# A change to a kernel

A Trainium2 kernel in Tile. Each change is traced through the code before it is run; then its result is given, and at the end why.

## The inputs

From the reference program:

~~~python
D_MODEL = 1024
BATCH = 1
SEQ = 1024
DEPTH = 2
DEC_BATCH = 8
DEC_SEQ = 8
PAST_LEN = 2048
PAGE_SIZE = 128
N_AB_LAYERS = (DEPTH + 1) // 2
N_C_LAYERS = DEPTH // 2
H_A = 4
DK_A = 64
DV_A = 128
RET_CHUNK = 128
H_B = 8
DH_B = 64
SWA_PAIRS = ((128, 1), (512, 4), (2048, 16))
SWA_MAX_WINDOW = 2048
S5_GROUP = 16
S5_GROUPS = D_MODEL // S5_GROUP
S5_STATE = 64
D_FF = -(-8 * D_MODEL // (3 * 256)) * 256
AB_WIDTHS = (H_A * DK_A, H_A * DK_A, H_A * DV_A, H_A * DV_A, H_B * DH_B, H_B * DH_B, H_B * DH_B)
AB_IN_WIDTH = sum(AB_WIDTHS)
AB_SPLITS = tuple(int(c) for c in np.cumsum(AB_WIDTHS)[:-1])
AB_MIX_WIDTH = H_A * DV_A + H_B * DH_B
EPS = 1e-6
NEG_INF = -1e30
kernel_name = "retnet_longnet_s5_hybrid_step"
~~~

The reference program's inputs, by name, type and shape:

~~~text
x_prompt: float32 [1, 1024, 1024]
x_sample: float32 [8, 8, 1024]
state_ret: float32 [1, 8, 4, 64, 128]
state_swa_k: float32 [1, 8, 2048, 8, 64]
state_swa_v: float32 [1, 8, 2048, 8, 64]
state_ssm_re: float32 [1, 8, 64, 64]
state_ssm_im: float32 [1, 8, 64, 64]
norm_mix: float32 [2, 1024]
norm_ffn: float32 [2, 1024]
norm_final: float32 [1024]
w_in_ab: float32 [1, 1024, 3072]
ret_gn: float32 [1, 512]
w_out_ab: float32 [1, 1024, 1024]
ssm_lam_re: float32 [1, 64, 64]
ssm_lam_im: float32 [1, 64, 64]
ssm_log_step: float32 [1, 64]
ssm_b_re: float32 [1, 64, 64, 16]
ssm_b_im: float32 [1, 64, 64, 16]
ssm_c_re: float32 [1, 64, 16, 64]
ssm_c_im: float32 [1, 64, 16, 64]
ssm_d: float32 [1, 1024]
w_glu: float32 [1, 1024, 2048]
w_ffn_in: float32 [2, 1024, 5632]
w_ffn_out: float32 [2, 2816, 1024]
~~~

## The kernel

This version passes the check below. Parts that the changes do not touch are left out, as marked.

~~~python
import math
from contextlib import ExitStack
import numpy as np
import concourse.bass as bass
import concourse.tile as tile
from concourse import mybir
from concourse._compat import with_exitstack
F32 = mybir.dt.float32
F32R = mybir.dt.float32r
I32 = mybir.dt.int32
AF = mybir.ActivationFunctionType
OP = mybir.AluOpType
PSUM = bass.MemoryType.PSUM
D = 1024
NP = 1024
NS = 64
NT = NP + NS
CH = 364
T = 3 * CH
TP = 1152
FF = 2816
NF = FF // 128
KT = D // 128
EPS = 1e-6
SLOPES = [2.0 ** -(h + 1) for h in range(8)]
def tables():
# ... lines 27 to 41 left out
    out["c_decs"] = (np.where(ok[:, None, :], np.exp(np.maximum(rs, 0)[:, None, :] * lg[None, :, None]), 0.0) / 8.0).reshape(64, 256)
    out["c_qds"] = np.exp((t + 1)[None, None, :] * lg.reshape(2, 2).T[hp][:, :, None]).reshape(128, 128)
    out["c_kds"] = (np.exp((7 - t)[:, None, None] * lg[None, None, :]) / 8.0 * (b[:, None, None] == np.arange(8)[None, :, None])).reshape(64, 32)
    out["c_g8"] = np.exp(8 * lg.reshape(2, 2).T[hp])
    def negbias(slope, dl):
        m = (dl <= 128).astype(np.int64) + ((dl % 4 == 0) & (dl <= 512)) + ((dl % 16 == 0) & (dl <= 2048))
        m = np.where(dl >= 0, m, 0)
        return np.where(m > 0, slope * dl - np.log(np.maximum(m, 1)), 1e30)
    dl = (7 * 128 + i)[:, None] - np.arange(1024)[None, :]
    out["c_bias"] = np.stack([negbias(s, dl) for s in SLOPES]).reshape(1024, 1024)
    pos = np.concatenate([np.arange(96)[:, None].repeat(8, 1).ravel() * 16 + np.tile(np.arange(8), 96), 1536 + np.arange(512)])
    sb = np.zeros((8, 128, 1344))
    for h in range(8):
        r = (h // 2) * 32 + (h % 2) * 8
        for tt in range(8):
            sb[:, r + tt, :1280] = negbias(SLOPES[h], 2048 + tt - pos)[None]
            d2 = negbias(SLOPES[h], tt - t)
# ... lines 59 to 64 stand in the diff
@with_exitstack
def step_kernel(ctx: ExitStack, tc, I, O, dbg=None, upto=99):
    nc = tc.nc
    V, S, G, PE, SP = nc.vector, nc.scalar, nc.gpsimd, nc.tensor, nc.sync
    f32 = lambda ap: ap.bitcast(F32)
    c3 = lambda ap: ap.rearrange("p (c n) -> p c n", c=3)
    def dump(name, ap):
        if dbg and name in dbg:
            SP.dma_start(dbg[name], ap)
    cst = ctx.enter_context(tc.tile_pool(name="cst", bufs=1))
    ident = cst.tile([128, 128], F32, name="ident")
    SP.dma_start(ident, I["c_ident"])
    gains = {}
    for nm, src in (("mix0", I["norm_mix"][0]), ("mix1", I["norm_mix"][1]), ("ffn0", I["norm_ffn"][0]), ("ffn1", I["norm_ffn"][1])):
        g = cst.tile([128, KT], F32, name="g_" + nm)
        SP.dma_start(g, src.rearrange("(k p) -> p k", p=128), allow_slow_non_contiguous=True)
        gains[nm] = g
    ones = cst.tile([128, 1], F32, name="ones")
# ... lines 83 to 90 left out
        V.tensor_tensor(lo, raw, f32(hi), op=OP.subtract)
        return hi, lo
    def split_a(src, hi, lo, eng=None):
        S.activation(hi, src, AF.Copy)
        (eng or V).tensor_tensor(lo, src, f32(hi), op=OP.subtract)
# ... lines 96 to 104 left out
        V.tensor_tensor(q, r, r, op=OP.mult)
        V.tensor_tensor(q, q, v, op=OP.mult)
        V.tensor_scalar(q, q, -0.5, 1.5, op0=OP.mult, op1=OP.add)
        o = pool.tile([128, n], F32, name="rs_o", bufs=1)
        V.tensor_tensor(o, r, q, op=OP.mult)
        return o
    def bcast_rows(rt, ps, dst):
        for j in range(3):
            for i in range(j * 4, min(9, j * 4 + 4)):
                n = min(128, T - i * 128)
                o = (i % 4) * 128
                PE.matmul(ps[j][:, o:o + n], lhsT=rt[:, i:i + 1].to_broadcast([128, 128]), rhs=ident[:, :n], start=True, stop=True)
            w = min(512, T - j * 512)
            S.activation(dst[:, j * 512:j * 512 + w], ps[j][:, :w], AF.Copy)
    def mm_fm(ps, wv, K, ah, al):
        hi, lo = wv
        n = K * 3
        j = 0
        for k in range(K):
            for w, a in ((hi, ah), (hi, al), (lo, ah)):
                for c in range(3):
                    PE.matmul(ps[:, c, :CH], lhsT=w(k), rhs=a(k, c), start=j == 0, stop=j == n - 1)
                j += 1
    va_d = tc.dram_tile([128, 9, 512], F32, name="va_d")
    vb_d = tc.dram_tile([128, 8, 512], F32, name="vb_d")
# ... lines 130 to 138 stand in the diff
    phA = ExitStack()
    hA = phA.enter_context(tc.tile_pool(name="hA", bufs=1))
    h_hi = hA.tile([128, KT, T], F32R, name="h_hi")
    h_lo = hA.tile([128, KT, T], F32R, name="h_lo")
    rt = hA.tile([128, 9], F32, name="rt")
    rb = hA.tile([128, T], F32, name="rbA")
    vbs = hA.tile([NS, 512], F32, name="vbs")
    wA = phA.enter_context(tc.tile_pool(name="wA", bufs=2))
    psA = phA.enter_context(tc.tile_pool(name="psA", bufs=2, space=PSUM))
    evA = phA.enter_context(tc.tile_pool(name="evA", bufs=2))
    def ch_tile():
        return psA.tile([128, 512], F32, name="ch", bufs=3)
    def unit_A(src, k):
        raw = wA.tile([128, 1024], F32, name="raw", bufs=2)
        SP.dma_start(raw.rearrange("p (k c) -> p k c", k=k), src.rearrange("(k p) c -> p k c", p=128))
        return [u.rearrange("p (k c) -> p k c", k=k) for u in split_w(wA, raw, "a", 2)]
    def v_tile(us, i, put):
        n = 128 if i < 8 else NS
        tk = slice(i * 128, i * 128 + n)
        pv = ch_tile()
# ... lines 159 to 167 left out
    def proj_v(c0, put):
        us = v_units(c0)
# ... lines 170 to 189 left out
    with tc.tile_pool(name="xt", bufs=2) as xp:
        def norm_tile(i):
# ... lines 192 to 202 left out
            for kk in range(2):
                ks = slice(kk * 4, kk * 4 + 4)
                pt = psA.tile([128, 4, 128], F32, name="tr")
# ... lines 206 to 217 left out
        us = v_units(2560)
# ... lines 219 to 223 left out
    bcast_rows(rt, [ch_tile() for _ in range(3)], rb)
    def proj(c0, dst, scale=1.0):
        wh, wl = unit_A(w_in[:, c0:c0 + 128], 8)
        for c in range(3):
            cs = slice(c * CH, (c + 1) * CH)
            pb = ch_tile()
# ... lines 230 to 259 left out
    for s in range(2):
        hs = slice(s * 64, s * 64 + 64)
        V.tensor_copy(qs[hs, :, :, s * 8:s * 8 + 8], q_b[hs, :, NP:NT].rearrange("p m (b t) -> p m b t", b=8))
    def sample_attention(b):
# ... lines 264 to 276 left out
        for g0, g1 in ((0, 4), (4, 8), (8, 10)):
            kt = sp.tile([128, 4, 512], F32, name="kt", bufs=1)
            w = (g1 - g0) * 128
            ps_ = psA.tile([128, 512], F32, name="sc")
            for a in range(g0, g1):
                kn = load(0, a)
                vt.append(load(1, a))
                pt = psA.tile([128, 4, 128], F32, name="tr")
# ... lines 285 to 303 left out
        S.activation(t, t, AF.Exp, scale=-1.0, bias=mn, accum_out=den)
# ... lines 305 to 307 left out
        for g0, g1 in ((0, 4), (4, 8), (8, 11)):
            pt = psA.tile([128, 4, 128], F32, name="tr")
# ... lines 310 to 325 left out
        V.tensor_scalar(oS, po, rd, None, op0=OP.mult)
        pt = psA.tile([128, 4, 128], F32, name="tr")
        PE.transpose(pt[:, 0], oS, ident)
        tk = slice(b * 8, b * 8 + 8)
        pr = pt[:, 0].rearrange("p (m q) -> p m q", m=4)
        for s in range(2):
            hs = slice(s * 64, s * 64 + 64)
# ... lines 333 to 364 left out
    mixp = phB.enter_context(tc.tile_pool(name="mix", bufs=1))
    m_hi = mixp.tile([128, KT, T], F32R, name="m_hi")
    m_lo = mixp.tile([128, KT, T], F32R, name="m_lo")
    zpad = mixp.tile([128, KT, 4], F32, name="zpad")
# ... lines 369 to 373 left out
    psB = phB1.enter_context(tc.tile_pool(name="psB", bufs=2, space=PSUM))
    sp = phB1.enter_context(tc.tile_pool(name="swa", bufs=2))
    rp = phB1.enter_context(tc.tile_pool(name="ret", bufs=2))
# ... lines 377 to 394 left out
    def ret_tile(nm="rx"):
# ... lines 396 to 405 left out
    def pad_q(q, n, qdt):
        for s in range(2):
            hs = slice(s * 64, s * 64 + 64)
            S.activation(qz[hs, s::2, :n], q[hs], AF.Copy)
            V.tensor_tensor(qsz[hs, s::2, :n], q[hs], qdt[hs], op=OP.mult)
    def groupnorm_out(po, n, c0, ga):
# ... lines 412 to 426 left out
        on = rp.tile([128, 4, 128], F32, name="on")
        for h in range(4):
            V.tensor_scalar(on[:n, h], po[:n, h], mv[:n, h, 0:1], rs[:n, h:h + 1], op0=OP.subtract, op1=OP.mult)
        pt = ret_tile()
# ... lines 431 to 434 left out
    def ret_chunk(c):
# ... lines 436 to 445 left out
        sm = rp.tile([128, 4, 128], F32, name="sm", bufs=1)
        V.tensor_tensor(sm, pss, dec, op=OP.mult)
# ... lines 448 to 453 left out
        for h in range(4):
            hs = slice((h % 2) * 64, (h % 2) * 64 + 64)
            PE.matmul(pst[hs, h // 2], lhsT=kt[:, h], rhs=va[:, h * 128:(h + 1) * 128], start=True, stop=True)
        for h in range(4):
            hs = slice((h % 2) * 64, (h % 2) * 64 + 64)
            V.scalar_tensor_tensor(st[hs, h], st[hs, h], g128[hs, h // 2:h // 2 + 1], pst[hs, h // 2], op0=OP.mult, op1=OP.add)
        groupnorm_out(po, 128, c * 128, ga)
    def ret_samples():
# ... lines 462 to 471 left out
        sm = rp.tile([128, 4, 128], F32, name="sm", bufs=1)
# ... lines 473 to 489 left out
        for b in range(8):
# ... lines 491 to 493 left out
            for h in range(4):
                hs = slice((h % 2) * 64, (h % 2) * 64 + 64)
# ... lines 496 to 506 left out
    def swa_unit(hp, i):
# ... lines 508 to 515 left out
        for s in range(2):
            hs = slice(s * 64, s * 64 + 64)
            S.activation(qz[hs, s], q_b[hs, hp, tk], AF.Copy)
        po = psB.tile([128, 128], F32, name="po")
        for s in range(2):
# ... lines 521 to 536 left out
            for j in range(0, n, 512):
                w = min(512, n - j)
                pt = psB.tile([128, 512], F32, name="tr")
# ... lines 540 to 562 left out
    xP = ctx.enter_context(tc.tile_pool(name="xP", bufs=1, side="right"))
    x = xP.tile([128, KT, T], F32, name="x")
    for k in range(KT):
        SP.dma_start(x[:, k], x_d[:, k])
    ssq = xP.tile([128, TP], F32, name="ssq")
    V.memset(ssq[:, T:], 0.0)
    s5c = xP.tile([128, 5, 64], F32, name="s5c")
    wP = ctx.enter_context(tc.tile_pool(name="wP", bufs=2, side="right"))
    wUx = ctx.enter_context(ExitStack())
    wU = wUx.enter_context(tc.tile_pool(name="wU", bufs=2, side="right"))
    def w_raw(src):
        raw = wP.tile([128, 2048], F32, name="raw")
        SP.dma_start(raw.rearrange("p (k c) -> p k c", k=8), src.rearrange("(k p) c -> p k c", p=128))
        return raw.rearrange("p (k c) -> p k c", k=8)
    def w_unit(raw, j):
        hi = wU.tile([128, 8, 128], F32R, name="wh_i")
        lo = wU.tile([128, 8, 128], F32R, name="wl_i")
        r = raw[:, :, j * 128:(j + 1) * 128]
# ... lines 581 to 586 stand in the diff
        else:
            sq = pool.tile([128, T], F32, name=tag, bufs=1)
# ... lines 589 to 600 stand in the diff
    sc_f = tc.dram_tile([128, 64, 2], F32, name="sc_f")
    fin_cs = xP.tile([64, 2, 64], F32, name="fin_cs")
    TWO_PI = 2.0 * math.pi
    C1, C2 = 6.28125, 0.0019350051879882812
    C3 = TWO_PI - C1 - C2
    MAGIC = 12582912.0
    def s5_prep1(pq):
        nn = [0]
# ... lines 609 to 611 left out
        def reduce_angle(t, k):
            V.tensor_scalar(k, t, 1.0 / TWO_PI, MAGIC, op0=OP.mult, op1=OP.add)
            V.tensor_scalar(k, k, MAGIC, None, op0=OP.subtract)
            for c in (C1, C2, C3):
                V.scalar_tensor_tensor(t, k, -c, t, op0=OP.mult, op1=OP.add)
# ... lines 617 to 643 left out
        V.tensor_scalar(xr, lre, dt, None, op0=OP.mult)
        V.tensor_scalar(th, lim, dt, None, op0=OP.mult)
        exp_acc(mag, xr)
        t1, t2, kk = tl([64, 64]), tl([64, 64]), tl([64, 64])
# ... lines 648 to 668 left out
        V.tensor_tensor(t1, lre, lre, op=OP.mult)
        V.tensor_tensor(t2, lim, lim, op=OP.mult)
        V.tensor_tensor(den, t1, t2, op=OP.add)
        V.reciprocal(den, den)
        V.tensor_tensor(t1, am1, lre, op=OP.mult)
        V.tensor_tensor(t2, ai, lim, op=OP.mult)
        V.tensor_tensor(t1, t1, t2, op=OP.add)
        V.tensor_tensor(ex[:, 0], t1, den, op=OP.mult)
        V.tensor_tensor(t1, ai, lre, op=OP.mult)
        V.tensor_tensor(t2, am1, lim, op=OP.mult)
        V.tensor_tensor(t1, t1, t2, op=OP.subtract)
        V.tensor_tensor(ex[:, 1], t1, den, op=OP.mult)
        V.tensor_tensor(t1, mag, mag, op=OP.mult)
        V.tensor_tensor(t1, t1, t1, op=OP.mult)
        V.tensor_tensor(ex[:, 2], t1, t1, op=OP.mult)
        V.tensor_scalar(ex[:, 3], th, 8.0, None, op0=OP.mult)
        reduce_angle(ex[:, 3], kk)
        V.tensor_scalar(t1, ex[:, 3], 16.0, None, op0=OP.mult)
        reduce_angle(t1, kk)
        V.tensor_scalar(t1, t1, 8.0, None, op0=OP.mult)
        reduce_angle(t1, kk)
        cos_sin(fin_cs[:, 0], fin_cs[:, 1], t1)
        yield
        sgn = tl([128, 1])
        SP.dma_start(sgn, I["c_sgn"])
        tb = tl([128, 22, 64])
# ... lines 695 to 701 stand in the diff
                V.tensor_copy(dup, srcs[i0 + i][:, None, :].to_broadcast([64, 2, 64]))
                PE.transpose(pt[:, i], dup.rearrange("g a n -> g (a n)"), ident[:64, :64])
            V.tensor_copy(tb[:, i0:i0 + m], pt[:, :m])
            yield
        arT, aiT = tb[:, 0:9], tb[:, 9:18]
        at = tl([128, 64, 6, 9])
        pm = lambda t: t.rearrange("p j g -> p g j")
        V.tensor_copy(at[:, :, 0], pm(arT))
# ... lines 710 to 716 left out
        G.dma_start(sc_a, at)
        V.tensor_copy(s5c[:, 0], tb[:, 20])
        V.tensor_copy(s5c[:, 1], at[:, :, 0, 8])
        V.tensor_copy(s5c[:, 2], at[:, :, 3, 8])
        ft = tl([128, 64, 2])
# ... lines 722 to 726 left out
        G.iota(io, pattern=[[1, 16]], base=0, channel_multiplier=0, allow_small_or_imprecise_dtypes=True)
# ... lines 728 to 730 left out
        for g0 in range(0, 64, 16):
# ... lines 732 to 741 left out
    def s5_prep2(es, after):
# ... lines 743 to 746 left out
        def loads(hd):
            gs = slice(hd * 2, hd * 2 + 2)
# ... lines 749 to 755 left out
            for a, b_ in (("ssm_b_re", "ssm_b_im"), ("ssm_b_im", "ssm_b_re")):
                t = p.tile([128, 2, 16], F32, name="B%d" % len(B), bufs=2)
                SP.dma_start(t[:64], I[a][0, gs].rearrange("g n p -> n g p"))
                SP.dma_start(t[64:], I[b_][0, gs].rearrange("g n p -> n g p"))
                B.append(t)
            Cs = p.tile([32, 3, 64], F32, name="Cs")
            for i, a in ((0, "ssm_c_re"), (1, "ssm_c_im"), (2, "ssm_c_re")):
                SP.dma_start(Cs[:, i], I[a][0, gs].rearrange("g p n -> (g p) n"))
# ... lines 764 to 770 stand in the diff
            V.tensor_copy(Cc.rearrange("n a g p -> n a (g p)"), pc)
            ld[hd] += (Cc,)
        u1 = p.tile([128, 2, 144], F32, name="u1")
        u2 = p.tile([128, 2, 144], F32, name="u2")
        def combine(tA, out, m1, tab1, m2, tab2, j0, j1, op):
            n = j1 - j0
            w = n * 16
            for u, m, tab in ((u1, m1, tab1), (u2, m2, tab2)):
                for g in range(2):
                    G.tensor_tensor(u[:, g, :w].rearrange("p (j q) -> p j q", q=16),
                                    m[:, g, None, :].to_broadcast([128, n, 16]),
                                    tA[:, g, tab, j0:j1, None].to_broadcast([128, n, 16]), op=OP.mult)
            G.tensor_tensor(out, u1[:, :, :w], u2[:, :, :w], op=op)
        def matrices(hd):
            tA, tF, tE, B, Cs, Cc = ld[hd]
            gs = slice(hd * 2, hd * 2 + 2)
            bc = lambda t: t[:, :, None].to_broadcast([128, 2, 16])
            fr, nf = bc(tF[:, :, 0]), bc(tF[:, :, 1])
            Bp = p.tile([128, 2, 2, 16], F32, name="Bp", bufs=2)
            tt = p.tile([128, 2, 2, 16], F32, name="tt")
# ... lines 791 to 800 left out
            combine(tA, Ox, Cc[:, 0], 2, Cc[:, 1], 1, 0, 9, OP.subtract)
            SP.dma_start(sc_all[:, gs, 128:256], Ox[:, :, 16:])
# ... lines 803 to 805 left out
            for g in range(2):
                c1, s1 = (tE[:, g, None, o:o + 16].to_broadcast([128, 8, 16]) for o in (0, 16))
                c2, s2 = (tE[:, g, o:o + 8, None].to_broadcast([128, 8, 16]) for o in (32, 41))
                v1 = u1[:, 0, :128].rearrange("p (a b) -> p a b", a=8)
                v2 = u2[:, 0, :128].rearrange("p (a b) -> p a b", a=8)
                for o, x1, x2, y1, y2, op in ((0, c1, c2, s1, s2, OP.subtract), (129, s1, c2, c1, s2, OP.add)):
                    G.tensor_tensor(v1, x1, x2, op=OP.mult)
                    G.tensor_tensor(v2, y1, y2, op=OP.mult)
                    G.tensor_tensor(Ex[:, g, o:o + 128].rearrange("p (a b) -> p a b", a=8), v1, v2, op=op)
            V.tensor_copy(Ex[:, :, 128:129], tE[:, :, 40:41])
            V.tensor_copy(Ex[:, :, 257:258], tE[:, :, 49:50])
            SP.dma_start(sc_all[:, gs, 256:514], Ex)
            yield
# ... lines 819 to 831 stand in the diff
            V.memset(Px[:, :, :112], 0.0)
            S.activation(Px[:, :, 112:], pp[:16], AF.Copy)
            dg = p.tile([16, 2, 16], F32, name="dg")
            V.tensor_tensor(dg, ident[:16, None, :16].to_broadcast([16, 2, 16]), d16[:, gs, None].to_broadcast([16, 2, 16]), op=OP.mult)
            V.tensor_tensor(Px[:, :, 112:128], Px[:, :, 112:128], dg, op=OP.add)
            SP.dma_start(sc_p[:, gs], Px)
        loads(0)
        yield
# ... lines 840 to 842 left out
                loads(hd + 1)
            yield from matrices(hd)
            if hd < 31:
                turn_c(hd + 1)
            if hd:
                turn(hd - 1)
            yield
        yield
# ... lines 851 to 860 stand in the diff
            raw = w_raw(I["w_out_ab"][0][:, mp * 256:(mp + 1) * 256])
            for j in range(2):
                m = mp * 2 + j
                wv = w_unit(raw, j)
                pb = psC.tile([128, 3, 512], F32, name="big")
                mm_fm(pb, wv, KT, lambda k, c: m_hi[:, k, c * CH:(c + 1) * CH], lambda k, c: m_lo[:, k, c * CH:(c + 1) * CH])
                V.tensor_tensor(c3(x[:, m]), pb[:, :, :CH], c3(x[:, m]), op=OP.add)
                square(tC, m)
                for _ in range(3):
                    next(pgen, None)
        for _ in pgen:
            pass
    phB.close()
# ... lines 874 to 1087 stand in the diff
    def caches(es, after):
        p = es.enter_context(tc.tile_pool(name="zero", bufs=1))
        yield
        z = p.tile([128, 512], F32, name="zero")
        V.memset(z, 0.0)
        for i in range(8):
            for nm in ("swa_k_prompt", "swa_v_prompt"):
                G.dma_start(O[nm][0, 0, i * 128:(i + 1) * 128].rearrange("p h d -> p (h d)"), z)
        yield
        for b in range(8):
            for nm in ("k", "v"):
                with tc.issue_after(after[0].ins):
# ... lines 1100 to 1112 stand in the diff
            ss = p.tile([128, 1], F32, name="ss")
            S.activation(jk[:n], pt[:n], AF.Square, accum_out=ss[:n])
            if n < 128:
                V.memset(ss[n:], 0.0)
            r = rstd_from(p, ss)
            y = p.tile([128, D], F32, name="y")
            V.scalar_tensor_tensor(y[:n], pt[:n], r[:n], gf[:n], op0=OP.mult, op1=OP.mult)
            if i < 8:
                SP.dma_start(O["y_prompt"][0, i * 128:(i + 1) * 128], y)
            else:
                SP.dma_start(O["y_sample"].rearrange("b t d -> (b t) d"), y[:NS])
_INS = ["x_prompt", "x_sample", "state_ret", "state_swa_k", "state_swa_v", "state_ssm_re", "state_ssm_im",
        "norm_mix", "norm_ffn", "norm_final", "w_in_ab", "ret_gn", "w_out_ab",
        "ssm_lam_re", "ssm_lam_im", "ssm_log_step", "ssm_b_re", "ssm_b_im", "ssm_c_re", "ssm_c_im", "ssm_d", "w_glu",
        "w_ffn_in", "w_ffn_out"]
# ... lines 1128 to 1133 left out
def kernel(**inputs):
# ... lines 1135 to 1137 left out
    arrays, I, O = {}, {}, {}
    for name in _INS:
        a = np.ascontiguousarray(inputs[name])
        arrays["in_" + name] = a
        I[name] = nc.dram_tensor("in_" + name, a.shape, mybir.dt.from_np(a.dtype), kind="ExternalInput").ap()
    for name, a in tables().items():
        arrays["in_" + name] = a
        I[name] = nc.dram_tensor("in_" + name, a.shape, F32, kind="ExternalInput").ap()
    for name, shape in _OUTS:
        O[name] = nc.dram_tensor("out_" + name, shape, F32, kind="ExternalOutput").ap()
# ... lines 1148 to 1151 left out
~~~

## The check

Each version is built for the chip and then run in the instruction-level simulator with its race detector on. The run must end, and the outputs must be finite and agree with the reference within bounds. A version can fail by a data race, a semaphore race, a deadlock, NaN or inf, wrong values, a read of memory that it has not written, or a refusal by the build. The simulator fills memory that was never written with NaN and refuses most reads of bytes that still belong to an earlier tile. Tile gives a tile its slot at its first write; tiles of one tag take their slots in the order in which the code first writes them, while other ready work may be reordered; a deadlock over slots is found when the kernel is built.

## Change 1, to the kernel above

~~~diff
--- before.py
+++ after.py
@@ -59,6 +59,8 @@
             sb[:, r + tt, 1280:] = np.where(b[None, :] == np.arange(8)[:, None], d2[None], 1e30)
     out["c_sb1"] = sb[0, :, :1024]
     out["c_sb2"] = sb[:, :, 1024:].reshape(1024, 320)
+    out["c_rep"] = i[:, None] % 8 == i[None, :] // 16
+    out["c_blk"] = i[:, None] // 8 == np.arange(16)[None, :]
     sg = np.ones((128, 1)); sg[64:] = -1
     out["c_sgn"] = sg
     return {k: np.ascontiguousarray(v.astype(np.float32)) for k, v in out.items()}
@@ -130,9 +132,9 @@
     ga_d = tc.dram_tile([128, 4, T], F32, name="ga_d")
     qa_d = tc.dram_tile([128, 2, T], F32, name="qa_d")
     ka_d = tc.dram_tile([128, 2, T], F32, name="ka_d")
-    osm = cst.tile([128, 4, NS], F32, name="osm")
     qkv = ExitStack()
     qkp = qkv.enter_context(tc.tile_pool(name="qkp", bufs=1, side="right"))
+    osm = qkp.tile([128, 4, NS], F32, name="osm")
     q_b = qkp.tile([128, 4, T], F32, name="q_b")
     k_b = qkp.tile([128, 4, T], F32, name="k_b")
     w_in = I["w_in_ab"][0]
@@ -581,6 +583,23 @@
         S.activation(hi, r, AF.Copy)
         V.tensor_tensor(lo, r, f32(hi), op=OP.subtract)
         return (lambda k: hi[:, k]), (lambda k: lo[:, k])
+    class Banks:
+        def __init__(self, name, bufs):
+            self.es = ctx.enter_context(ExitStack())
+            self.n, self.bufs = 0, bufs
+            self.pools = []
+            self.add(name)
+        def add(self, name):
+            self.pools.append(self.es.enter_context(tc.tile_pool(name=name, bufs=2, space=PSUM)))
+        def more(self, name):
+            self.add(name)
+        def big(self):
+            self.n += 1
+            return self.pools[self.n % len(self.pools)].tile([128, 3, 512], F32, name="big", bufs=self.bufs)
+        def sm(self):
+            return self.pools[-1].tile([128, 512], F32, name="sm", bufs=2)
+        def close(self):
+            self.es.close()
     def square(pool, m, tag="sq"):
         if m == 0:
             S.activation(ssq[:, :T], x[:, 0], AF.Square)
@@ -589,12 +608,11 @@
             S.activation(sq, x[:, m], AF.Square)
             V.tensor_tensor(ssq[:, :T], ssq[:, :T], sq, op=OP.add)
     def stats(pool, ps):
-        pr = ps.tile([128, 16], F32, name="sm")
+        pr = ps.sm()
         for i in range(9):
             PE.matmul(pr[:, i:i + 1], lhsT=ssq[:, i * 128:(i + 1) * 128], rhs=ones, start=True, stop=True)
         return rstd_from(pool, pr[:, :9])
-    sc_all = tc.dram_tile([128, 64, 514], F32, name="sc_all")
-    sc_t = tc.dram_tile([128, 64, 128], F32, name="sc_t")
+    sc_all = tc.dram_tile([128, 64, 642], F32, name="sc_all")
     sc_p = tc.dram_tile([16, 64, 240], F32, name="sc_p")
     sc_a = tc.dram_tile([128, 64, 6, 9], F32, name="sc_a")
     sc_e = tc.dram_tile([128, 64, 50], F32, name="sc_e")
@@ -695,7 +713,7 @@
         srcs = [pw[:, j, c] for c in range(2) for j in range(9)] + [ex[:, j] for j in range(4)]
         dup = tl([64, 2, 64])
         for i0 in range(0, 22, 6):
-            pt = psC.tile([128, 6, 64], F32, name="sm")
+            pt = psX.sm()[:, :384].rearrange("p (a b) -> p a b", a=6)
             m = min(6, 22 - i0)
             for i in range(m):
                 dup = pq.tile([64, 2, 64], F32, name="dup", bufs=2)
@@ -764,7 +782,7 @@
             ld[hd] = tA, tF, tE, B, Cs
         def turn_c(hd):
             Cs = ld[hd][4]
-            pc = psC.tile([128, 2, 32], F32, name="sm")
+            pc = psX.sm()[:, :64].rearrange("p (a b) -> p a b", a=2)
             for i in range(2):
                 PE.transpose(pc[:, i], Cs[:, i:i + 2].rearrange("r a n -> r (a n)"), ident[:32, :32])
             Cc = p.tile([128, 2, 2, 16], F32, name="Cc", bufs=2)
@@ -819,13 +837,13 @@
         def turn(hd):
             Bp, Sx, Ox = mid.pop(hd)
             gs = slice(hd * 2, hd * 2 + 2)
-            ps_ = psC.tile([128, 2, 128], F32, name="sm")
+            ps_ = psX.sm()[:, :256].rearrange("p (a b) -> p a b", a=2)
             for g in range(2):
                 PE.transpose(ps_[:, g], Sx[:, g], ident)
             So = p.tile([128, 2, 128], F32, name="So")
             S.activation(So, ps_, AF.Copy)
             SP.dma_start(sc_all[:, gs, 0:128], So)
-            pp = psC.tile([128, 2, 128], F32, name="sm")
+            pp = psX.sm()[:, :256].rearrange("p (a b) -> p a b", a=2)
             for g in range(2):
                 PE.matmul(pp[:16, g], lhsT=Bp[:, 0, g], rhs=Ox[:, g, :128], start=True, stop=True)
             Px = p.tile([128, 2, 258], F32, name="Ex")[:16, :, :240]
@@ -851,10 +869,10 @@
         turn(31)
         yield
         for s in range(8):
-            SP.dma_start(sc_t[s * 16:s * 16 + 16], sc_p[:, :, 112 - 16 * s:240 - 16 * s])
+            SP.dma_start(sc_all[s * 16:s * 16 + 16, :, 514:], sc_p[:, :, 112 - 16 * s:240 - 16 * s])
         yield
-    psX = ctx.enter_context(ExitStack())
-    psC = psX.enter_context(tc.tile_pool(name="psC", bufs=2, space=PSUM))
+    psX = Banks("psC", 2)
+    psC = psX.pools[0]
     with tc.tile_pool(name="tmpC", bufs=2) as tC, tc.tile_pool(name="prep1", bufs=1) as pq:
         pgen = s5_prep1(pq)
         for mp in range(4):
@@ -874,214 +892,255 @@
     dump("x1", x)
     if upto < 4:
         return
-    def ffn(l, bg, after):
-        with ExitStack() as es:
-            hp_ = es.enter_context(tc.tile_pool(name="ffh", bufs=1))
-            rb = ssq[:, :T]
-            hh = hp_.tile([128, KT, T], F32R, name="hh")
-            hl = hp_.tile([128, KT, T], F32R, name="hl")
-            g = gains["ffn%d" % l]
-            for k in range(KT):
-                S.activation(hh[:, k], x[:, k], AF.Identity, scale=g[:, k:k + 1])
-                V.scalar_tensor_tensor(hl[:, k], x[:, k], g[:, k:k + 1], f32(hh[:, k]), op0=OP.mult, op1=OP.subtract)
-            fp = es.enter_context(tc.tile_pool(name="ffw", bufs=2))
-            bgen_after = [None]
-            bgen = bg(es, bgen_after)
-            win, wout = I["w_ffn_in"][l], I["w_ffn_out"][l]
-            ah = lambda k, c: hh[:, k, c * CH:(c + 1) * CH]
-            al = lambda k, c: hl[:, k, c * CH:(c + 1) * CH]
-            acts, outs = {}, {}
-            def out_proj(gi, last):
-                for m in range(KT):
-                    pb = psC.tile([128, 3, 512], F32, name="big")
-                    ms = slice(m * 128, (m + 1) * 128)
-                    us = [outs[2 * gi], outs[2 * gi + 1]]
-                    aa = [acts[2 * gi], acts[2 * gi + 1]]
-                    mm_fm(pb, (lambda k: us[k][0][:, ms], lambda k: us[k][1][:, ms]), 2,
-                          lambda k, c: aa[k][0][:, c * CH:(c + 1) * CH], lambda k, c: aa[k][1][:, c * CH:(c + 1) * CH])
-                    V.tensor_tensor(c3(x[:, m]), pb[:, :, :CH], c3(x[:, m]), op=OP.add)
-                    if last and after:
-                        square(fp, m, "a")
-            for gi in range(NF // 2):
-                rg = w_raw(win[:, gi * 256:(gi + 1) * 256])
-                ru = w_raw(win[:, FF + gi * 256:FF + (gi + 1) * 256])
-                for j in range(2):
-                    f = gi * 2 + j
-                    wv = w_unit(rg, j)
-                    pg = psC.tile([128, 3, 512], F32, name="big")
-                    mm_fm(pg, wv, KT, ah, al)
-                    if f == 0:
-                        bcast_rows(stats(hp_, psC), [psC.tile([128, 512], F32, name="sm") for _ in range(3)], rb)
-                    sg = fp.tile([128, T], F32, name="sg", bufs=1)
-                    V.tensor_tensor(c3(sg), pg[:, :, :CH], c3(rb), op=OP.mult)
-                    S.activation(sg, sg, AF.Silu)
-                    pool_op = G.tensor_tensor(sg, sg, rb, op=OP.mult)
-                    bgen_after[0] = pool_op
-                    wv = w_unit(ru, j)
-                    pu = psC.tile([128, 3, 512], F32, name="big")
-                    mm_fm(pu, wv, KT, ah, al)
-                    a = fp.tile([128, T], F32, name="a", bufs=1)
-                    V.tensor_tensor(c3(a), pu[:, :, :CH], c3(sg), op=OP.mult)
-                    oh = fp.tile([128, T], F32R, name="a_hi", bufs=3)
-                    ol = fp.tile([128, T], F32R, name="a_lo", bufs=3)
-                    split_a(a, oh, ol)
-                    acts[f] = (oh, ol)
-                    for _ in range(3):
-                        next(bgen, None)
-                    if j == 0:
-                        if gi:
-                            out_proj(gi - 1, False)
-                        ro = wP.tile([128, 2048], F32, name="raw").rearrange("p (k c) -> p k c", k=2)
-                        SP.dma_start(ro, wout[gi * 256:(gi + 1) * 256].rearrange("(k p) c -> p k c", p=128))
-                        for jj in range(2):
-                            oh = fp.tile([128, D], F32R, name="wh_o", bufs=2)
-                            ol = fp.tile([128, D], F32R, name="wl_o", bufs=2)
-                            split_a(ro[:, jj], oh, ol)
-                            outs[gi * 2 + jj] = (oh, ol)
-                    for _ in range(3):
-                        next(bgen, None)
-            for _ in bgen:
-                pass
-            out_proj(NF // 2 - 1, True)
-    ffn(0, s5_prep2, True)
-    dump("x2", x)
-    if upto < 5:
-        return
-    psX.close()
+    def ffn(l, bg, turn_over):
+        es = ctx.enter_context(ExitStack())
+        ps = psX
+        fp = es.enter_context(tc.tile_pool(name="ffw", bufs=2))
+        eh = ctx.enter_context(ExitStack())
+        hp_ = eh.enter_context(tc.tile_pool(name="ffh", bufs=1))
+        rb = ssq[:, :T]
+        hh = hp_.tile([128, KT, T], F32R, name="hh")
+        hl = hp_.tile([128, KT, T], F32R, name="hl")
+        g = gains["ffn%d" % l]
+        for k in range(KT):
+            S.activation(hh[:, k], x[:, k], AF.Identity, scale=g[:, k:k + 1])
+            V.scalar_tensor_tensor(hl[:, k], x[:, k], g[:, k:k + 1], f32(hh[:, k]), op0=OP.mult, op1=OP.subtract)
+        bgen_after = [None]
+        bgen = bg(eh, bgen_after)
+        win, wout = I["w_ffn_in"][l], I["w_ffn_out"][l]
+        ah = lambda k, c: hh[:, k, c * CH:(c + 1) * CH]
+        al = lambda k, c: hl[:, k, c * CH:(c + 1) * CH]
+        acts, outs = {}, {}
+        def out_proj(gi, hook=None):
+            for m in range(KT):
+                pb = ps.big()
+                ms = slice(m * 128, (m + 1) * 128)
+                us = [outs[2 * gi], outs[2 * gi + 1]]
+                aa = [acts[2 * gi], acts[2 * gi + 1]]
+                mm_fm(pb, (lambda k: us[k][0][:, ms], lambda k: us[k][1][:, ms]), 2,
+                      lambda k, c: aa[k][0][:, c * CH:(c + 1) * CH], lambda k, c: aa[k][1][:, c * CH:(c + 1) * CH])
+                V.tensor_tensor(c3(x[:, m]), pb[:, :, :CH], c3(x[:, m]), op=OP.add)
+                if hook:
+                    hook(m)
+        for gi in range(NF // 2):
+            rg = w_raw(win[:, gi * 256:(gi + 1) * 256])
+            ru = w_raw(win[:, FF + gi * 256:FF + (gi + 1) * 256])
+            for j in range(2):
+                f = gi * 2 + j
+                wv = w_unit(rg, j)
+                pg = ps.big()
+                mm_fm(pg, wv, KT, ah, al)
+                if f == 0:
+                    bcast_rows(stats(hp_, ps), [ps.sm() for _ in range(3)], rb)
+                sg = fp.tile([128, T], F32, name="sg", bufs=1)
+                V.tensor_tensor(c3(sg), pg[:, :, :CH], c3(rb), op=OP.mult)
+                S.activation(sg, sg, AF.Silu)
+                pool_op = G.tensor_tensor(sg, sg, rb, op=OP.mult)
+                bgen_after[0] = pool_op
+                wv = w_unit(ru, j)
+                pu = ps.big()
+                mm_fm(pu, wv, KT, ah, al)
+                a = fp.tile([128, T], F32, name="a", bufs=1)
+                V.tensor_tensor(c3(a), pu[:, :, :CH], c3(sg), op=OP.mult)
+                oh = fp.tile([128, T], F32R, name="a_hi", bufs=3)
+                ol = fp.tile([128, T], F32R, name="a_lo", bufs=3)
+                split_a(a, oh, ol)
+                acts[f] = (oh, ol)
+                for _ in range(3):
+                    next(bgen, None)
+                if j == 0:
+                    if gi:
+                        out_proj(gi - 1)
+                    ro = wP.tile([128, 2048], F32, name="raw").rearrange("p (k c) -> p k c", k=2)
+                    SP.dma_start(ro, wout[gi * 256:(gi + 1) * 256].rearrange("(k p) c -> p k c", p=128))
+                    for jj in range(2):
+                        oh = fp.tile([128, T], F32R, name="wh_o", bufs=2)
+                        ol = fp.tile([128, T], F32R, name="wl_o", bufs=2)
+                        split_a(ro[:, jj], oh[:, :D], ol[:, :D])
+                        outs[gi * 2 + jj] = (oh, ol)
+                for _ in range(3):
+                    next(bgen, None)
+        for _ in bgen:
+            pass
+        eh.close()
+        out_proj(NF // 2 - 1, turn_over(fp))
+        return es
     h_d = tc.dram_tile([KT, 128, 8, 136], F32, name="h_d")
     z_d = tc.dram_tile([KT, 128, 8, 136], F32, name="z_d")
-    zs = ExitStack()
-    zp = zs.enter_context(tc.tile_pool(name="zp", bufs=1))
-    z_hi = zp.tile([128, KT, T], F32R, name="z_hi")
-    z_lo = zp.tile([128, KT, T], F32R, name="z_lo")
-    zpad = zp.tile([128, KT, 4], F32, name="zpad")
-    V.memset(zpad, 0.0)
-    V.tensor_copy(z_hi[:, :, NT:], zpad)
-    V.tensor_copy(z_lo[:, :, NT:], zpad)
     perm = lambda ap: ap.rearrange("p (c s) -> p s c", s=8)
-    pz = zs.enter_context(tc.tile_pool(name="s5s", bufs=1))
-    x0 = pz.tile([128, 8, 64], F32, name="x0")
-    xe = pz.tile([128, 8, 64], F32, name="xe")
-    psS_ = ExitStack()
-    psS = psS_.enter_context(tc.tile_pool(name="psS", bufs=2, space=PSUM))
-    rb = ssq[:, :T]
-    with tc.tile_pool(name="s5i", bufs=2) as p:
-        rt = stats(p, psS)
-        bcast_rows(rt, [psS.tile([128, 512], F32, name="g1", bufs=6) for _ in range(3)], rb)
+    zs = ctx.enter_context(ExitStack())
+    ss_ = ctx.enter_context(ExitStack())
+    z_hi, z_lo, s5 = [], [], {}
+    def s5_start(fp):
+        p = zs.enter_context(tc.tile_pool(name="zp", bufs=4))
+        for i in range(3):
+            z_hi.append(lambda: fp.tile([128, T], F32R, name="a_hi", bufs=3))
+            z_hi.append(lambda: fp.tile([128, T], F32R, name="a_lo", bufs=3))
+        z_hi.append(lambda: fp.tile([128, T], F32, name="sg", bufs=1).bitcast(F32R))
+        z_hi.append(lambda: fp.tile([128, T], F32, name="a", bufs=1).bitcast(F32R))
+        for i in range(2):
+            z_lo.append(lambda: fp.tile([128, T], F32R, name="wh_o", bufs=2))
+            z_lo.append(lambda: fp.tile([128, T], F32R, name="wl_o", bufs=2))
+        for i in range(4):
+            z_lo.append(lambda: p.tile([128, T], F32R, name="z_lo"))
+        p = ss_.enter_context(tc.tile_pool(name="s5", bufs=2))
+        s5["p"] = p
+        s5["hz"] = [p.tile([128, T], F32, name="hz%d" % i, bufs=1) for i in range(2)]
+        for t in s5["hz"]:
+            V.memset(t[:, NT:], 0.0)
+        rep, blk = p.tile([128, 128], F32, name="rep", bufs=1), p.tile([128, 16], F32, name="blk", bufs=1)
+        SP.dma_start(rep, I["c_rep"])
+        SP.dma_start(blk, I["c_blk"])
+        s5["rep"], s5["blk"] = rep, blk
+        x0 = s5["x0"] = p.tile([128, 8, 64], F32, name="x0", bufs=1)
+        xe = s5["xe"] = p.tile([128, 8, 64], F32, name="xe", bufs=1)
         re_in = I["state_ssm_re"][0].rearrange("b g n -> (b g) n")
         im_in = I["state_ssm_im"][0].rearrange("b g n -> (b g) n")
         for i in range(4):
-            xl = p.tile([128, 3, 64], F32, name="xl")
+            xl = p.tile([128, 3, 64], F32, name="xl", bufs=1)
             for j, src in enumerate((re_in, im_in, re_in)):
                 SP.dma_start(xl[:, j], src[i * 128:(i + 1) * 128])
-            px = psS.tile([128, 2, 128], F32, name="sm")
+            px = psX.sm().rearrange("p (j n) -> p j n", j=4)
             for j in range(2):
                 PE.transpose(px[:, j], xl[:, j:j + 2].rearrange("r a n -> r (a n)"), ident)
             v = lambda t: t[:, 2 * i:2 * i + 2]
             pv = lambda j: px[:, j].rearrange("p (b g) -> p b g", b=2)
             V.tensor_copy(v(x0), pv(0))
             V.tensor_tensor(v(xe), pv(0), s5c[:, 1, None, :].to_broadcast([128, 2, 64]), op=OP.mult)
-            tm = p.tile([128, 2, 64], F32, name="xtm")
+            tm = p.tile([128, 2, 64], F32, name="xtm", bufs=1)
             V.tensor_tensor(tm, pv(1), s5c[:, 2, None, :].to_broadcast([128, 2, 64]), op=OP.mult)
             V.tensor_tensor(v(xe), v(xe), tm, op=OP.add)
-    with tc.tile_pool(name="s5", bufs=2) as p:
-        fz = p.tile([128, 64], F32, name="fz", bufs=1)
-        NZ = 4
-        Zc = [p.tile([128, 136], F32, name="Zc%d" % i, bufs=1) for i in range(NZ)]
-        Zs = [p.tile([128, 136], F32, name="Zs%d" % i, bufs=1) for i in range(NZ)]
-        for t in Zc + Zs:
-            V.memset(t, 0.0)
-        for k in range(KT):
-            hs = p.tile([128, 8, 136], F32, name="hs", bufs=1)
-            V.scalar_tensor_tensor(hs, perm(x[:, k, :NT]), gains["mix1"][:, k:k + 1], perm(rb[:, :NT]), op0=OP.mult, op1=OP.mult)
-            SP.dma_start(h_d[k], hs)
-            U = p.tile([128, 8, 136], F32, name="U")
-            for s in range(8):
-                SP.dma_start(U[s * 16:s * 16 + 16], h_d[k, :, s].rearrange("(g p) c -> p g c", p=16))
-            ys = p.tile([128, 8, 136], F32, name="ys", bufs=1)
-            for hf in range(2):
-                g0 = k * 8 + hf * 4
-                tb = p.tile([128, 4, 514], F32, name="tb")
-                SP.dma_start(tb, sc_all[:, g0:g0 + 4])
-                tt = p.tile([128, 4, 128], F32, name="tt")
-                SP.dma_start(tt, sc_t[:, g0:g0 + 4])
-                S2 = p.tile([128, 4, 128], F32, name="S2")
-                S.activation(S2[:, :, :64], tb[:, :, 64:128], AF.Copy)
-                S.activation(S2[:, :, 64:], tb[:, :, :64], AF.Copy, scale=-1.0)
-                O2 = p.tile([128, 4, 128], F32, name="O2")
-                S.activation(O2[:64], tb[64:, :, 128:256], AF.Copy)
-                S.activation(O2[64:], tb[:64, :, 128:256], AF.Copy, scale=-1.0)
-                for gi in range(4):
-                    g = g0 + gi
-                    u = U[:, hf * 4 + gi]
-                    pb = psS.tile([128, 512], F32, name="g1", bufs=6)
-                    X, X2, Y = (pb[:, j * 136:(j + 1) * 136] for j in range(3))
-                    PE.matmul(X, lhsT=tb[:, gi, 0:128], rhs=u, start=True, stop=True)
-                    PE.matmul(X2, lhsT=S2[:, gi], rhs=u, start=True, stop=True)
-                    PE.matmul(Y, lhsT=tt[:, gi], rhs=u, start=True, stop=False)
-                    t1 = p.tile([128, 128], F32, name="t1", bufs=3)
-                    t2 = p.tile([128, 128], F32, name="t2", bufs=3)
-                    V.tensor_tensor(t1, X[:, :128], tb[:, gi, 257:385], op=OP.mult)
-                    V.tensor_tensor(t2, X2[:, :128], tb[:, gi, 386:514], op=OP.mult)
-                    V.tensor_tensor(xe[:, :, g], X[:, 128:], xe[:, :, g], op=OP.add)
-                    V.tensor_tensor(t1, t1, t2, op=OP.add)
-                    zt = p.tile([128, 128], F32, name="zt", bufs=3)
-                    V.tensor_tensor_scan(zt, s5c[:, 0, g:g + 1].to_broadcast([128, 128]), t1, initial=0.0, op0=OP.mult, op1=OP.add)
-                    zc, zn = Zc[g % NZ], Zs[g % NZ]
-                    G.tensor_tensor(zc[:, 1:128], zt[:, :127], tb[:, gi, 257:384], op=OP.mult)
-                    G.tensor_tensor(zn[:, 1:128], zt[:, :127], tb[:, gi, 386:513], op=OP.mult)
-                    S.activation(zc[:, 128:], x0[:, :, g], AF.Copy)
-                    S.activation(fz[:, g:g + 1], zt[:, 127:128], AF.Copy)
-                    PE.matmul(Y, lhsT=tb[:, gi, 128:256], rhs=zc, start=False, stop=False)
-                    PE.matmul(Y, lhsT=O2[:, gi], rhs=zn, start=False, stop=True)
-                    S.activation(ys[:, hf * 4 + gi], Y, AF.Gelu_apprx_tanh)
-            for t in range(8):
-                S.dma_start(z_d[k, :, t].rearrange("(g p) c -> p g c", p=16), ys[t * 16:t * 16 + 16])
-            zt_ = p.tile([128, NT], F32, name="zT", bufs=1)
-            SP.dma_start(zt_, z_d[k].rearrange("f s c -> f (s c)"))
-            S.activation(z_hi[:, k, :NT], zt_, AF.Copy)
-            V.tensor_tensor(z_lo[:, k, :NT], zt_, f32(z_hi[:, k, :NT]), op=OP.subtract)
-        pf = psS.tile([128, 128], F32, name="sm")
-        PE.transpose(pf[:64], fz, ident)
-        fo = p.tile([64, 2, 64], F32, name="fo", bufs=1)
-        ft = p.tile([64, 64], F32, name="ft", bufs=1)
-        zr, zi = pf[:64, :64], pf[:64, 64:]
-        for o, a, b, op in ((0, fin_cs[:, 0], fin_cs[:, 1], OP.subtract), (1, fin_cs[:, 1], fin_cs[:, 0], OP.add)):
-            V.tensor_tensor(fo[:, o], zr, a, op=OP.mult)
-            V.tensor_tensor(ft, zi, b, op=OP.mult)
-            V.tensor_tensor(fo[:, o], fo[:, o], ft, op=op)
-        SP.dma_start(O["ssm_re_prompt"][0, 0], fo[:, 0])
-        SP.dma_start(O["ssm_im_prompt"][0, 0], fo[:, 1])
-        for i in range(4):
-            px = psS.tile([128, 128], F32, name="sm")
-            PE.transpose(px, xe[:, 2 * i:2 * i + 2].rearrange("p b g -> p (b g)"), ident)
-            xo = p.tile([128, 128], F32, name="xo")
-            V.tensor_copy(xo, px)
-            for j, nm in enumerate(("ssm_re_sample", "ssm_im_sample")):
-                SP.dma_start(O[nm][0].rearrange("b g n -> (b g) n")[i * 128:(i + 1) * 128], xo[:, j * 64:j * 64 + 64])
+        def hook(m):
+            square(fp, m, "a")
+            hs = s5["hz"][m % 2][:, :NT].rearrange("p (s c) -> p s c", s=8)
+            S.activation(hs, perm(x[:, m, :NT]), AF.Identity, scale=gains["mix1"][:, m:m + 1])
+            SP.dma_start(h_d[m], hs)
+        return hook
+    ffn0 = ffn(0, s5_prep2, s5_start)
+    dump("x2", x)
+    if upto < 5:
+        return
+    p = s5["p"]
+    U = {}
+    def load_u(k):
+        U[k] = p.tile([128, 8, 136], F32, name="U", bufs=4)
+        for s in range(8):
+            SP.dma_start(U[k][s * 16:s * 16 + 16], h_d[k, :, s].rearrange("(g p) c -> p g c", p=16))
+    for k in range(3):
+        load_u(k)
+    rt = stats(p, psX)
+    rtb = p.tile([128, 9, 16], F32, name="rtb", bufs=1)
+    V.tensor_tensor(rtb, rt[:, :, None].to_broadcast([128, 9, 16]), s5["blk"][:, None, :].to_broadcast([128, 9, 16]), op=OP.mult)
+    pr = psX.sm()
+    PE.matmul(pr[:, :144], lhsT=s5["rep"], rhs=rtb.rearrange("p a b -> p (a b)"), start=True, stop=True)
+    rU = p.tile([128, 136], F32, name="rU", bufs=1)
+    V.tensor_copy(rU, pr[:, :136])
+    psX.close()
+    psX = Banks("psD", 1)
+    psS_ = ExitStack()
+    psS = psS_.enter_context(tc.tile_pool(name="psS", bufs=2, space=PSUM))
+    x0, xe = s5["x0"], s5["xe"]
+    fz = p.tile([128, 64], F32, name="fz", bufs=1)
+    NZ = 3
+    Zc = [p.tile([128, 2, 136], F32, name="Zc%d" % i, bufs=1) for i in range(NZ)]
+    Zs = [p.tile([128, 2, 136], F32, name="Zs%d" % i, bufs=1) for i in range(NZ)]
+    for t in Zc + Zs:
+        V.memset(t, 0.0)
+    def z_back(k):
+        zT = s5["hz"][k % 2]
+        SP.dma_start(zT[:, :NT], z_d[k].rearrange("f s c -> f (s c)"))
+        z_hi[k], z_lo[k] = z_hi[k](), z_lo[k]()
+        split_a(zT, z_hi[k], z_lo[k])
+    for k in range(KT):
+        if k + 3 < KT:
+            load_u(k + 3)
+        G.tensor_tensor(U[k], U[k], rU[:, None, :].to_broadcast([128, 8, 136]), op=OP.mult)
+        for hf in range(4):
+            g0 = k * 8 + hf * 2
+            q = g0 // 2
+            tb = p.tile([128, 2, 642], F32, name="tb", bufs=4)
+            SP.dma_start(tb, sc_all[:, g0:g0 + 2])
+            S2 = p.tile([128, 2, 128], F32, name="S2")
+            S.activation(S2[:, :, :64], tb[:, :, 64:128], AF.Copy)
+            S.activation(S2[:, :, 64:], tb[:, :, :64], AF.Copy, scale=-1.0)
+            O2 = p.tile([128, 2, 128], F32, name="O2")
+            S.activation(O2[:64], tb[64:, :, 128:256], AF.Copy)
+            S.activation(O2[64:], tb[:64, :, 128:256], AF.Copy, scale=-1.0)
+            t1 = p.tile([128, 2, 128], F32, name="t1")
+            t2 = p.tile([128, 2, 128], F32, name="t2")
+            for gi in range(2):
+                u = U[k][:, hf * 2 + gi]
+                pb = psS.tile([128, 512], F32, name="gx", bufs=3)
+                X, X2 = (pb[:, j * 136:(j + 1) * 136] for j in range(2))
+                PE.matmul(X, lhsT=tb[:, gi, 0:128], rhs=u, start=True, stop=True)
+                PE.matmul(X2, lhsT=S2[:, gi], rhs=u, start=True, stop=True)
+                V.tensor_tensor(t1[:, gi], X[:, :128], tb[:, gi, 257:385], op=OP.mult)
+                V.tensor_tensor(t2[:, gi], X2[:, :128], tb[:, gi, 386:514], op=OP.mult)
+                V.tensor_tensor(xe[:, :, g0 + gi], X[:, 128:], xe[:, :, g0 + gi], op=OP.add)
+            V.tensor_tensor(t1, t1, t2, op=OP.add)
+            zt = p.tile([128, 2, 128], F32, name="zt")
+            for gi in range(2):
+                V.tensor_tensor_scan(zt[:, gi], s5c[:, 0, g0 + gi:g0 + gi + 1].to_broadcast([128, 128]), t1[:, gi], initial=0.0, op0=OP.mult, op1=OP.add)
+            zc, zn = Zc[q % NZ], Zs[q % NZ]
+            G.tensor_tensor(zc[:, :, 1:128], zt[:, :, :127], tb[:, :, 257:384], op=OP.mult)
+            G.tensor_tensor(zn[:, :, 1:128], zt[:, :, :127], tb[:, :, 386:513], op=OP.mult)
+            V.tensor_copy(zc[:, :, 128:], x0[:, :, g0:g0 + 2].rearrange("p b g -> p g b"))
+            V.tensor_copy(fz[:, g0:g0 + 2, None], zt[:, :, 127:128])
+            Y = psS.tile([128, 2, 256], F32, name="gy", bufs=2)
+            for gi in range(2):
+                PE.matmul(Y[:, gi, :136], lhsT=tb[:, gi, 514:642], rhs=U[k][:, hf * 2 + gi], start=True, stop=False)
+                PE.matmul(Y[:, gi, :136], lhsT=tb[:, gi, 128:256], rhs=zc[:, gi], start=False, stop=False)
+                PE.matmul(Y[:, gi, :136], lhsT=O2[:, gi], rhs=zn[:, gi], start=False, stop=True)
+            S.activation(U[k][:, hf * 2:hf * 2 + 2], Y[:, :, :136], AF.Gelu_apprx_tanh)
+            if hf == 1 and k:
+                z_back(k - 1)
+        for t in range(8):
+            SP.dma_start(z_d[k, :, t].rearrange("(g p) c -> p g c", p=16), U[k][t * 16:t * 16 + 16])
+    z_back(KT - 1)
+    pf = psS.tile([128, 512], F32, name="gy", bufs=2)
+    PE.transpose(pf[:64, :128], fz, ident)
+    fo = p.tile([64, 2, 64], F32, name="fo", bufs=1)
+    ft = p.tile([64, 64], F32, name="ft", bufs=1)
+    zr, zi = pf[:64, :64], pf[:64, 64:128]
+    for o, a, b, op in ((0, fin_cs[:, 0], fin_cs[:, 1], OP.subtract), (1, fin_cs[:, 1], fin_cs[:, 0], OP.add)):
+        V.tensor_tensor(fo[:, o], zr, a, op=OP.mult)
+        V.tensor_tensor(ft, zi, b, op=OP.mult)
+        V.tensor_tensor(fo[:, o], fo[:, o], ft, op=op)
+    SP.dma_start(O["ssm_re_prompt"][0, 0], fo[:, 0])
+    SP.dma_start(O["ssm_im_prompt"][0, 0], fo[:, 1])
+    for i in range(4):
+        px = psS.tile([128, 512], F32, name="gy", bufs=2)
+        PE.transpose(px[:, :128], xe[:, 2 * i:2 * i + 2].rearrange("p b g -> p (b g)"), ident)
+        xo = p.tile([128, 128], F32, name="xo", bufs=1)
+        V.tensor_copy(xo, px[:, :128])
+        for j, nm in enumerate(("ssm_re_sample", "ssm_im_sample")):
+            SP.dma_start(O[nm][0].rearrange("b g n -> (b g) n")[i * 128:(i + 1) * 128], xo[:, j * 64:j * 64 + 64])
     psS_.close()
-    psX = ctx.enter_context(ExitStack())
-    psC = psX.enter_context(tc.tile_pool(name="psD", bufs=2, space=PSUM))
-    with tc.tile_pool(name="glu", bufs=2) as p:
-        wg = I["w_glu"][0]
-        for mp in range(4):
-            rv = w_raw(wg[:, mp * 256:(mp + 1) * 256])
-            rg = w_raw(wg[:, D + mp * 256:D + (mp + 1) * 256])
-            for j in range(2):
-                m = mp * 2 + j
-                zh = lambda k, c: z_hi[:, k, c * CH:(c + 1) * CH]
-                zl = lambda k, c: z_lo[:, k, c * CH:(c + 1) * CH]
-                pg = psC.tile([128, 3, 512], F32, name="big")
-                mm_fm(pg, w_unit(rg, j), KT, zh, zl)
-                sg = p.tile([128, T], F32, name="sg")
-                S.activation(c3(sg), pg[:, :, :CH], AF.Sigmoid)
-                pv = psC.tile([128, 3, 512], F32, name="big")
-                mm_fm(pv, w_unit(rv, j), KT, zh, zl)
-                V.tensor_tensor(c3(sg), pv[:, :, :CH], c3(sg), op=OP.mult)
-                xv = perm(x[:, m, :NT])
-                V.tensor_tensor(xv, xv, sg[:, :NT].rearrange("p (s c) -> p s c", s=8), op=OP.add)
-                square(p, m)
+    psX.more("psE")
+    ss_.close()
+    gl = ExitStack()
+    p = gl.enter_context(tc.tile_pool(name="glu", bufs=2))
+    wg = I["w_glu"][0]
+    zh = lambda k, c: z_hi[k][:, c * CH:(c + 1) * CH]
+    zl = lambda k, c: z_lo[k][:, c * CH:(c + 1) * CH]
+    for mp in range(4):
+        rv = w_raw(wg[:, mp * 256:(mp + 1) * 256])
+        rg = w_raw(wg[:, D + mp * 256:D + (mp + 1) * 256])
+        for j in range(2):
+            m = mp * 2 + j
+            pg = psX.big()
+            mm_fm(pg, w_unit(rg, j), KT, zh, zl)
+            sg = p.tile([128, T], F32, name="sg")
+            S.activation(c3(sg), pg[:, :, :CH], AF.Sigmoid)
+            pv = psX.big()
+            mm_fm(pv, w_unit(rv, j), KT, zh, zl)
+            V.tensor_tensor(c3(sg), pv[:, :, :CH], c3(sg), op=OP.mult)
+            xv = perm(x[:, m, :NT])
+            V.tensor_tensor(xv, xv, sg[:, :NT].rearrange("p (s c) -> p s c", s=8), op=OP.add)
+            square(p, m)
+    gl.close()
     zs.close()
+    ffn0.close()
     dump("x3", x)
     if upto < 6:
         return
@@ -1100,13 +1159,13 @@
                     G.dma_start(O["swa_%s_sample" % nm][0, b, :2040], I["state_swa_" + nm][0, b, 8:])
                 for _ in range(7):
                     yield
-    ffn(1, caches, False)
-    with tc.tile_pool(name="fin", bufs=3) as p, tc.tile_pool(name="psF", bufs=1, space=PSUM) as psF:
+    ffn(1, caches, lambda fp: None).close()
+    with tc.tile_pool(name="fin", bufs=3) as p:
         gf = p.tile([128, D], F32, name="gf", bufs=1)
         SP.dma_start(gf, I["norm_final"][None, :].to_broadcast([128, D]))
         for i in range(9):
             n = 128 if i < 8 else NS
-            pt = psC.tile([128, 3, 512], F32, name="big").rearrange("p c n -> p (c n)")[:, :D]
+            pt = psX.big().rearrange("p c n -> p (c n)")[:, :D]
             for k in range(KT):
                 PE.transpose(pt[:n, k * 128:(k + 1) * 128], x[:, k, i * 128:i * 128 + n], ident)
             jk = p.tile([128, D], F32, name="jk", bufs=1)
~~~

### Trace

1. Hunks in order.
- `tables`: adds `c_rep` and `c_blk`.
- `osm` moves from `cst` to `qkp`.
- New class `Banks` hands out PSUM tags `big` (3 banks each) and `sm` (2 slots).
- `stats` takes `ps.sm()`. `sc_all` widens from 514 to 642 columns and `sc_t` goes.
- `s5_prep1`, `turn_c` and `turn` draw from `psX.sm()`. The Toeplitz blocks go to `sc_all[..., 514:]`.
- `psX` becomes a `Banks`, and `psC` its first pool.
- `ffn`: pool `ffw` opens first and outlives `ffh`. `wh_o`/`wl_o` grow from D to T columns. The last `out_proj` runs a hook.
- S5: z is kept in slots of `ffw` plus `zp`. The norm scale moves from `hs` to `U` by `rU`. Groups go in pairs with new tags and buffer counts.
- GLU reads `z_hi[k]`, `z_lo[k]`. The final stage uses `psX.big()`.

2. Does `rU` hold the right scale? Partition m of U is s*16+p, and column c means token c*8+s. `rep[k, m]` is 1 where k%8 == m//16 = s. `blk[k, j]` is 1 where k//8 == j. So `pr[m, i*16+j]` sums to rt[j*8+s, i], token i*128+j*8+s, whose c is i*16+j. First: m=0, column 0 gives token 0. Last: m=127, column 135 has i=8, j=7, s=7, which is token 1087. Columns 136 to 143 are not copied. This agrees with `rb` in the old code, given that `i` in `tables` is the 128-long arange that `dl = (7 * 128 + i)[:, None]` uses.

3. Are columns 514:642 of `sc_all` written before `tb` reads them? `SP.dma_start(sc_all[s * 16:s * 16 + 16, :, 514:], sc_p[:, :, 112 - 16 * s:240 - 16 * s])` covers source 112:240 for s=0 and 0:128 for s=7, always 128 wide, and 8*16 partitions. `for _ in bgen: pass` drains the generator before the last `out_proj`. All 642 columns have writers.

4. PSUM banks. `psC`: two `big` slots of 3 banks and two `sm`, which is 8. After `psX.close()`: `psD` has one `big` (3), and `psS` has `gx` 3 and `gy` 2, again 8. After `psS_.close()` and `psX.more("psE")`: 3 + 3 + 2 = 8. `Y` is [128, 2, 256] F32, 2048 bytes, one bank. The group for gi=0 ends before gi=1 begins in TensorE order. The Trainium skill's PSUM page says a `first_mm` clears bits and not data, so the gi=0 sum stays. No bank is exceeded.

5. Do the slots deadlock? `U` has 4 slots: U[0..2] are loaded early, k=0 loads U[3], and k=1 loads U[4], which needs U[0] free. U[0]'s last reader is the `z_d` store, written at the end of k=0. The last load is U[7] at k=4, needing U[3], whose store closed in k=3. `z_hi` takes `a_hi`, `a_lo` three times, then `sg`, then `a`, at `z_back`. By then the last `out_proj` has read the activations, and the hook's `square(fp, m, "a")` tiles are done. `z_lo` takes two each of `wh_o`, `wl_o`, then four of `zp`. Nothing waits on a later instruction.

6. Columns NT:T of z: `V.memset(t[:, NT:], 0.0)` fills the last four columns of both `hz`, and neither the hook nor `z_back` writes past NT. `split_a` reads all 1092 columns, each written. `xe` and `x0` are filled over all four i in `s5_start`. GpSimd operands (`U`, `rU`, `zt`, `tb`, `zc`, `zn`) are all in SBUF.

7. Space in the S5 phase. Which pools are open? `ffw` is held by `es` until `ffn0.close()`, `zp` by `zs`, and `s5` by `ss_`. On the right stand `xP`, `wP`, `wU`. No printed line closes `wUx`, and the GLU still calls `w_unit`. Per partition, in bytes:
- Right: `x` 34944, `ssq` 4608, `s5c` 1280, `fin_cs` 512, `raw` 2*8192 = 16384, `wh_i` and `wl_i` 4*4096 = 16384. Sum 74112.
- `ffw`: 1+1+3+3+2+2 = 12 slots of 4368 = 52416.
- `zp`: 4*4368 = 17472.
- `s5`: `hz` 8736, `rep` 512, `blk` 64, `x0` and `xe` 4096, `xl` 768, `xtm` 512, `U` 4*4352 = 17408, `rtb` 576, `rU` 544, `fz` 256, `Zc` and `Zs` 6*1088 = 6528, `tb` 4*5136 = 20544, `S2` 2048, `O2` 2048, `t1` and `t2` 4096, `zt` 2048, `fo` 512, `ft` 256, `xo` 512. Sum 72064, without the small tiles of `rstd_from`.

Total: 74112 + 52416 + 17472 + 72064 = 216064, before `cst`, which holds at least `ident` 512, gains 128 and `ones` 4.

8. The limit: the SBUF page gives 224 KiB active less 16 KiB of DMA scratch, about 208 KiB, or about 212,800. The total is over by about 3,200, and by at least about 3,900 with the visible `cst` tiles. Is the sum too harsh a reading? Test it on the passing version. There `zp` has 69888 + 128, `s5s` 4096, and `s5`: `fz` 256, `Zc`/`Zs` 4352, `hs` 4352, `U` 8704, `ys` 4352, `tb` 16448, `tt` 4096, `S2` and `O2` 8192, `t1`, `t2`, `zt` 4608, `zT` 4352, `fo` and `ft` 768, `xo` 1024, which is 61504. With the right side 74112 the sum is 209728. The visible `cst` tiles, `osm` 1024 included, add 1668, making 211396. That fits by at most about 1,400, so the same arithmetic admits the passing code.

9. The growth: z storage is the same 16 tiles, 69888. The rest goes from 65728 to 72064, plus 6336. `osm` leaving `cst` gives back 1024. Net growth is 5312 against a slack of at most about 1,400. The larger `tb` (16448 to 20544) and `U` (8704 to 17408) outweigh what `hs`, `ys`, `tt` and `zT` gave up. Could slots be shared across tags? Without `offset=`, different tags hold separate slots, and `U`, `tb`, `hz` and the `Z` tiles are all live inside the k loop.

10. Remaining places. In `ffn` the growth is 4*272 = 1088 less 1024, or 64 bytes; the pool of `s5_prep2` is partly left out, so that total cannot be formed. In the GLU `s5` is closed, which leaves room. `osm`'s reader is in left-out lines; its new pool also holds `q_b` and `k_b`, used by phase B.

11. Weighing: arithmetic, banks, slot order and written bytes hold in the new S5 path. The one fault found is the SBUF total of the S5 phase, met at build on every schedule, before any run. The doubt is the exact capacity that the builder grants. The forecast is a refusal for lack of SBUF space when pool `s5` is placed; failing that, the version should pass.

Verdict before the run: the build refuses it (chance of passing: 33 in 100).

### Result

The version deadlocked.

~~~text
DeadlockException: Deadlock detected!
Tile raw_18314 (needed by I-18315, InstDMACopy from kernel.py::577) is waiting for a slot of tag 'raw' (without tag= or offset=, a tile's tag is its name) of pool 'wP' (bufs=2); all of that tag's slots are held by raw_17990, raw_17992.
Tile wh_i_18154 (needed by I-18156, InstActivation from kernel.py::583) is waiting for a slot of tag 'wh_i' (without tag= or offset=, a tile's tag is its name) of pool 'wU' (bufs=2); all of that tag's slots are held by wh_i_17995, wh_i_18074.
Tile z_lo_17854 (needed by I-17856, InstTensorTensor from kernel.py::97) is waiting for a slot of tag 'z_lo' (without tag= or offset=, a tile's tag is its name) of pool 's5' (bufs=2); all of that tag's slots are held by z_lo_17522, z_lo_17688.
If the tiles on a line above must be live at the same time, raise bufs= for their tag or give some of them another tag.
  line 1207, in kernel: with tile.TileContext(nc) as tc:
~~~

## Trying a fix

The message puts tag `z_lo` in pool `s5` (bufs=2), although `zp` was opened with `bufs=4` for it. In `s5_start` the change's `lambda: p.tile([128, T], F32R, name="z_lo")` looks `p` up when called, and by then `p` is pool `s5`. `z_lo[4]` and `z_lo[5]` fill both slots until the GLU; `z_lo[6]` finds none. GLU matmuls need all eight, so the `raw` and `wh_i` waits follow. The repair can bind `zp` where the lambda is made; more slots in `s5` would not do, since `s5` closes before the GLU. With `zp` holding 17472 bytes, step 7's 216064 applies, while the failing version needed 207328. So one `tb` slot (5136) and one `Zc`/`Zs` pair (2176) must go. No other printed slot lambda rebinds its pool.

~~~diff
--- before.py
+++ after.py
@@ -983,5 +983,5 @@
             z_lo.append(lambda: fp.tile([128, T], F32R, name="wl_o", bufs=2))
         for i in range(4):
-            z_lo.append(lambda: p.tile([128, T], F32R, name="z_lo"))
+            z_lo.append(lambda zp=p: zp.tile([128, T], F32R, name="z_lo"))
         p = ss_.enter_context(tc.tile_pool(name="s5", bufs=2))
         s5["p"] = p
@@ -1042,5 +1042,5 @@
     x0, xe = s5["x0"], s5["xe"]
     fz = p.tile([128, 64], F32, name="fz", bufs=1)
-    NZ = 3
+    NZ = 2
     Zc = [p.tile([128, 2, 136], F32, name="Zc%d" % i, bufs=1) for i in range(NZ)]
     Zs = [p.tile([128, 2, 136], F32, name="Zs%d" % i, bufs=1) for i in range(NZ)]
@@ -1059,5 +1059,5 @@
             g0 = k * 8 + hf * 2
             q = g0 // 2
-            tb = p.tile([128, 2, 642], F32, name="tb", bufs=4)
+            tb = p.tile([128, 2, 642], F32, name="tb", bufs=3)
             SP.dma_start(tb, sc_all[:, g0:g0 + 2])
             S2 = p.tile([128, 2, 128], F32, name="S2")
~~~

Four `zp` slots serve `z_lo[4]` to `z_lo[7]` and stay open through the GLU. The S5 total becomes 208752, or 209396 with the visible `cst` tiles, against 211396 in the passing version; the small `rstd_from` tiles fit in that gap. Fewer `tb` and `Z` slots only add waits on earlier readers. The remaining risks are the space of `s5_prep2`, partly unprinted, and a race or wrong value that the deadlock hid. A pass is likely. Chance of passing: 82 in 100.

The patched version passed the check.

The run confirms that binding `zp` ends the deadlock; the patched version was not run on a chip. The patch cures the fault but gives up one `tb` slot and one `Zc`/`Zs` pair of the change. "must go" is not proven: no run tried the binding alone, and by step 8's limit the `tb` slot alone would do, 211572 with the visible `cst` tiles, before the `rstd_from` tiles.

## Why change 1 failed

The rule comes from Python and from the message: a lambda looks up a captured local name when it is called, so the pool that grants the slot is the one bound then. Tiles live together need that many slots there. Before the change `z_hi` and `z_lo` were whole tiles, made at once by `zp.tile`, so no later binding could move them.

On a chip. The build stops while the instructions are being ordered, so no program exists and nothing reaches a chip.

The trace in hindsight. Step 5 failed: "`z_lo` takes two each of `wh_o`, `wl_o`, then four of `zp`. Nothing waits on a later instruction." It took the pool from the line that opens it and passed over the rebinding of `p` in the same function. Step 1 made the same assumption with "`ffw` plus `zp`". Step 11 repeats the error where it says that "slot order" holds in the new S5 path.

Steps 7 to 9 inherit it. "`zp`: 4*4368 = 17472" is not allocated in the failing version; pool `s5` holds 2*4368 = 8736 instead. The total of 207328 becomes 207972 with the 644 visible bytes of `cst`, which is about 4,900 under the limit of step 8. Step 9's "z storage is the same 16 tiles, 69888" is false here: there are 14 slots, 61152 bytes, so its growth of 5312 becomes a decrease of 3424. Apart from that, step 9 is false where it says that the larger `tb` and `U` "outweigh what `hs`, `ys`, `tt` and `zT` gave up": the two add 12800 bytes and the four gave up 17152, so the growth that it counts also needs `hz`, 8736. The overrun, ranked first, is not in the failing version. The patched version uses all four slots of `zp` but is 7312 bytes smaller elsewhere, so its pass does not settle whether step 7's full total would be refused.

To carry over. When a change stores lambdas that allocate tiles, find what each captured pool name is bound to when the lambda is called, not where it is written. Then compare the slots that the tag has in that pool, by the tile's own `bufs` or else the pool's, with the number of its tiles that must be live together.
